# A change to a kernel

A Trainium2 kernel in Tile. Each change is traced through the code before it is run; then its result is given, and at the end why.

## The inputs

From the reference program:

~~~python
D_MODEL = 2048
BATCH = 1
SEQ = 512
DEPTH = 1
D_MIX = D_MODEL
ATTN_WIDTH = D_MIX // 2
CONV_WIDTH = D_MIX - ATTN_WIDTH
HEAD_DIM = 128
N_ATTN_HEADS = ATTN_WIDTH // HEAD_DIM
CONV_KERNEL = 31
Q_BLOCK = 128
RMS_EPS = 1e-6
LN_EPS = 1e-5
IN_SPLITS = [ATTN_WIDTH, 2 * ATTN_WIDTH, 3 * ATTN_WIDTH, 4 * ATTN_WIDTH,
             4 * ATTN_WIDTH + CONV_WIDTH, 4 * ATTN_WIDTH + 2 * CONV_WIDTH]
D_IN = 4 * ATTN_WIDTH + 3 * CONV_WIDTH
kernel_name = "hybrid_stickbreak_conformer_layer"
_drawn_inputs = setup_inputs
def setup_inputs(seed: int = 0) -> dict:
    key = jax.random.key(seed)
    ks = jax.random.split(key, 11)
    x = jax.random.normal(ks[0], (BATCH, SEQ, D_MODEL), jnp.float32)
    g_pre = 1.0 + 0.02 * jax.random.normal(ks[1], (D_MODEL,), jnp.float32)
    w_in = jax.random.normal(ks[2], (D_MODEL, D_IN), jnp.float32) * D_MODEL ** -0.5
    conv_w = jax.random.normal(ks[3], (CONV_KERNEL, 1, CONV_WIDTH), jnp.float32) * CONV_KERNEL ** -0.5
    conv_b = 0.02 * jax.random.normal(ks[4], (CONV_WIDTH,), jnp.float32)
    ln_g = 1.0 + 0.02 * jax.random.normal(ks[5], (CONV_WIDTH,), jnp.float32)
    ln_b = 0.02 * jax.random.normal(ks[6], (CONV_WIDTH,), jnp.float32)
    w_pw2 = jax.random.normal(ks[7], (CONV_WIDTH, CONV_WIDTH), jnp.float32) * CONV_WIDTH ** -0.5
    b_pw2 = 0.02 * jax.random.normal(ks[8], (CONV_WIDTH,), jnp.float32)
    w_out = jax.random.normal(ks[9], (D_MIX, D_MODEL), jnp.float32) * D_MIX ** -0.5
    g_post = 1.0 + 0.02 * jax.random.normal(ks[10], (D_MODEL,), jnp.float32)
    return {"x": x, "g_pre": g_pre, "w_in": w_in, "conv_w": conv_w, "conv_b": conv_b,
            "ln_g": ln_g, "ln_b": ln_b, "w_pw2": w_pw2, "b_pw2": b_pw2,
            "w_out": w_out, "g_post": g_post}
def setup_inputs(seed=0):
    import zlib
    import numpy as np
    out = dict(_drawn_inputs(seed))
    spreads = {}
    factors = {'conv_b': 2.804, 'ln_g': 4.752, 'ln_b': 5.604, 'b_pw2': 3.722, 'g_post': 4.055}
    for name, (base, spread) in spreads.items():
        noise = np.random.default_rng([zlib.crc32(name.encode()), seed]).standard_normal(out[name].shape)
        drawn = base * np.exp(spread * noise) if base else spread * noise
        out[name] = __import__('jax').numpy.asarray(drawn.astype(out[name].dtype))
    for name, factor in factors.items():
        out[name] = (out[name] * factor).astype(out[name].dtype)
    return out
~~~

## The kernel

This version passes the check below.

~~~python
import math
from collections import deque
from contextlib import ExitStack, nullcontext
from functools import partial
import concourse.bass as bass
import concourse.tile as tile
from concourse import mybir
from concourse._compat import with_exitstack
from concourse.masks import make_identity
F32 = mybir.dt.float32
F32R = mybir.dt.float32r
AF = mybir.ActivationFunctionType
ALU = mybir.AluOpType
P = 128
S = 512
D = 2048
KT = D // P
NT = S // P
WID = 1024
CT = WID // P
NH = 8
TAPS = 31
RMS_EPS = 1e-6
LN_EPS = 1e-5
QK_SCALE = 1.0 / math.sqrt(128.0)
LN_EXP = "natural_log_exp_and_others"
C_Q, C_K, C_V, C_ZA, C_U, C_G, C_ZC = (i * WID for i in range(7))
Z_OFF = {3: 0, 2: 512, 0: 896, 1: 1024}
A_OFF = {0: 0, 1: 512, 3: 896, 2: 1024}
ZW = 1280
SOFTMAX_TICKS, SPLIT_TICKS = 4, 2
LATER = 300
SUMS_FROM = 8
@with_exitstack
def hybrid_layer(
    ctx: ExitStack,
    tc: tile.TileContext,
    x: bass.AP,
    g_pre: bass.AP,
    w_in: bass.AP,
    conv_w: bass.AP,
    conv_b: bass.AP,
    ln_g: bass.AP,
    ln_b: bass.AP,
    w_pw2: bass.AP,
    b_pw2: bass.AP,
    w_out: bass.AP,
    g_post: bass.AP,
    out: bass.AP,
):
    nc = tc.nc
    xf = x.flatten_outer_dims()
    of = out.flatten_outer_dims()
    const = ctx.enter_context(tc.tile_pool(name="const", bufs=1))
    act8 = ctx.enter_context(tc.tile_pool(name="act8", bufs=8))
    raws = ctx.enter_context(tc.tile_pool(name="raws", bufs=2))
    his = ctx.enter_context(tc.tile_pool(name="his", bufs=2))
    los = ctx.enter_context(tc.tile_pool(name="los", bufs=2))
    t2p = ctx.enter_context(tc.tile_pool(name="t2p", bufs=32))
    small = ctx.enter_context(tc.tile_pool(name="small", bufs=4))
    dram = ctx.enter_context(tc.tile_pool(name="dram", bufs=1, space=bass.MemoryType.DRAM))
    mmp = ctx.enter_context(tc.tile_pool(name="mmp", bufs=4, space=bass.MemoryType.PSUM))
    start = ExitStack()
    trp = start.enter_context(tc.tile_pool(name="trp", bufs=4, space=bass.MemoryType.PSUM))
    early = start.enter_context(tc.tile_pool(name="early", bufs=1))
    att = ExitStack()
    def t2(name, dt=F32):
        return t2p.tile([P, S], dt, tag="t2", name=name)
    def late(name, dt=F32):
        return late_pool.tile([P, S], dt, tag="late", name=name)
    def mm(name):
        return mmp.tile([P, S], F32, tag="mm", name=name)
    def f32(ap):
        return ap.bitcast(F32)
    def split(hi, lo, src, scale=None):
        if scale is None:
            nc.scalar.activation(hi, src, AF.Copy)
            nc.vector.tensor_tensor(out=lo, in0=src, in1=f32(hi), op=ALU.subtract)
        else:
            nc.scalar.activation(hi, src, AF.Copy, scale=scale)
            nc.vector.scalar_tensor_tensor(
                out=lo, in0=src, scalar=scale, in1=f32(hi), op0=ALU.mult, op1=ALU.subtract
            )
    def rsqrt_table(y, v):
        nc.scalar.activation(y, v, AF.Ln)
        nc.scalar.activation(y, y, AF.Exp, scale=-0.5)
    def rsqrt_step(y, v, t):
        if v.shape[1] == 1:
            nc.vector.scalar_tensor_tensor(
                out=t, in0=y, scalar=v, in1=y, op0=ALU.mult, op1=ALU.mult
            )
        else:
            nc.vector.tensor_tensor(out=t, in0=y, in1=y, op=ALU.mult)
            nc.vector.tensor_tensor(out=t, in0=t, in1=v, op=ALU.mult)
        nc.vector.tensor_scalar(out=t, in0=t, scalar1=-0.5, scalar2=1.5, op0=ALU.mult, op1=ALU.add)
        nc.vector.tensor_tensor(out=y, in0=y, in1=t, op=ALU.mult)
    def rsqrt(y, v, t):
        rsqrt_table(y, v)
        rsqrt_step(y, v, t)
    nc.scalar.preload_act_table_set(LN_EXP)
    ident = const.tile([P, P], F32, name="ident")
    make_identity(nc, ident)
    mean_f = const.tile([P, 1], F32, name="mean_f")
    nc.gpsimd.memset(mean_f, 1.0 / WID)
    mean_w = const.tile([P, P], F32R, name="mean_w")
    nc.gpsimd.tensor_copy(mean_w, mean_f.to_broadcast([P, P]))
    xts = [[t2(f"x{m}_{j}") for j in range(4)] for m in range(NT)]
    def load_x(m, j):
        nc.sync.dma_start(xts[m][j], xf[m * P : (m + 1) * P, j * S : (j + 1) * S])
    h_hi = [act8.tile([P, 4, S], F32R, tag="act", name=f"h_hi{j}") for j in range(4)]
    h_lo = [act8.tile([P, 4, S], F32R, tag="act", name=f"h_lo{j}") for j in range(4)]
    g_rows = early.tile([KT, P], F32, name="g_rows")
    g_col = const.tile([P, KT], F32, name="g_col")
    def turn_g():
        ps = trp.tile([P, S], F32, tag="tr", name="g_ps")
        nc.tensor.transpose(ps[:, :KT], g_rows, ident[:KT, :KT])
        nc.vector.tensor_copy(g_col, ps[:, :KT])
    NV = TAPS + 4
    V_CB, V_LG, V_LB, V_PB = TAPS, TAPS + 1, TAPS + 2, TAPS + 3
    vec = const.tile([P, CT, NV], F32, name="vec")
    rows = early.tile([NV, WID], F32, name="rows")
    def load_vectors():
        nc.sync.dma_start(rows[0:TAPS, :], conv_w.rearrange("k o c -> (k o) c"))
        for i, src in ((V_CB, conv_b), (V_LG, ln_g), (V_LB, ln_b), (V_PB, b_pw2)):
            nc.sync.dma_start(rows[i : i + 1, :], src[None, :])
    def turn_vectors():
        ps = trp.tile([P, S], F32, tag="tr", name="vec_ps")
        for c in range(CT):
            nc.tensor.transpose(
                ps[:, c * NV : (c + 1) * NV], rows[:, c * P : (c + 1) * P], ident[:NV, :NV],
            )
        nc.vector.tensor_copy(
            vec, ps[:, : CT * NV].rearrange("p (c v) -> p c v", v=NV)
        )
    sums = [small.tile([P, 4], F32, tag="ss", name=f"ss{m}") for m in range(NT)]
    def square(m, j, eng=None):
        junk = t2(f"junk{m}_{j}")
        total = sums[m][:, j : j + 1]
        if eng is None:
            nc.scalar.activation(junk, xts[m][j], AF.Square, accum_out=total)
        else:
            eng.tensor_tensor_reduce(
                out=junk, in0=xts[m][j], in1=xts[m][j], scale=1.0, scalar=0.0,
                op0=ALU.mult, op1=ALU.add, accum_out=total,
            )
    roots = {}
    def root_table(m):
        v = small.tile([P, 1], F32, tag="v", name=f"v{m}")
        y = small.tile([P, 1], F32, tag="y", name=f"y{m}")
        nc.vector.reduce_sum(out=v, in_=sums[m], axis=mybir.AxisListType.X)
        nc.vector.tensor_scalar(
            out=v, in0=v, scalar1=1.0 / D, scalar2=RMS_EPS, op0=ALU.mult, op1=ALU.add
        )
        rsqrt_table(y, v)
        roots[m] = y, v
    def root(m):
        y, v = roots[m]
        rsqrt_step(y, v, small.tile([P, 1], F32, tag="t", name=f"t{m}"))
        return y
    whole = {}
    def turn_x(m, j):
        ps = trp.tile([P, S], F32, tag="tr", name=f"xT{m}_{j}")
        for i in range(4):
            cs = slice(i * P, (i + 1) * P)
            nc.tensor.transpose(ps[:, cs], xts[m][j][:, cs], ident)
        if m == 0:
            whole[j] = early.tile([P, 4, S], F32, tag="whole", bufs=3, name=f"xw{j}")
        src = ps.rearrange("p (i t) -> p i t", i=4)
        ms = slice(m * P, (m + 1) * P)
        hi, lo = h_hi[j][:, :, ms], h_lo[j][:, :, ms]
        nc.scalar.activation(hi, src, AF.Copy)
        nc.scalar.copy(whole[j][:, :, ms], src)
        nc.vector.tensor_tensor(out=lo, in0=src, in1=f32(hi), op=ALU.subtract)
    rbc = []
    def broadcast_roots():
        ps = trp.tile([P, S], F32, tag="tr", name="r_ps")
        for m in range(NT):
            wide = t2(f"rw{m}")[:, :P]
            nc.vector.tensor_copy(wide, roots[m][0].to_broadcast([P, P]))
            nc.tensor.transpose(ps[:, m * P : (m + 1) * P], wide, ident)
        rbc.append(t2("rbc"))
        nc.scalar.copy(rbc[0], ps)
    def norm(k):
        x = whole[k // 4][:, k % 4, :]
        nc.vector.scalar_tensor_tensor(
            out=x, in0=x, scalar=g_col[:, k : k + 1], in1=rbc[0], op0=ALU.mult, op1=ALU.mult
        )
        split(h_hi[k // 4][:, k % 4, :], h_lo[k // 4][:, k % 4, :], x)
    floor = [0]
    def stream(src, kn, name, ahead=2000):
        ahead = min(ahead, tc.cur_priority - floor[0])
        with tc.high_priority(offset=ahead) if ahead > 0 else nullcontext():
            raw, hi, lo = fetch(src, kn, name)
            split(hi, lo, raw)
        return hi, lo
    def fetch(src, kn, name):
        n = src.shape[1]
        raw = raws.tile([P, kn, n], F32, tag="raw", name=f"r_{name}")
        hi = his.tile([P, kn, n], F32R, tag="hi", name=f"h_{name}")
        lo = los.tile([P, kn, n], F32R, tag="lo", name=f"l_{name}")
        nc.sync.dma_start(raw, src.rearrange("(k p) c -> p k c", p=P))
        return raw, hi, lo
    steps = []
    latest = [None]
    class Step:
        def __init__(self, load, units):
            self.load, self.units = load, units
    def mm3(ps, w, a, first, last):
        (wh, wl), (ah, al) = w, a
        nc.tensor.matmul(ps, wh, ah, start=first, stop=False)
        nc.tensor.matmul(ps, wh, al, start=False, stop=False)
        latest[0] = nc.tensor.matmul(ps, wl, ah, start=False, stop=last).ins
    def h_at(k, lo=0, hi=S):
        return h_hi[k // 4][:, k % 4, lo:hi], h_lo[k // 4][:, k % 4, lo:hi]
    def pair(c0, post, name):
        ps = {}
        def unit(half, i):
            def go(w):
                hi, lo = w
                if half == 0:
                    ps[i] = mm(f"{name}_{i}")
                cs = slice(i * P, (i + 1) * P)
                for k in range(8):
                    mm3(
                        ps[i], (hi[:, k, cs], lo[:, k, cs]), h_at(half * 8 + k),
                        half == 0 and k == 0, half == 1 and k == 7,
                    )
                if half == 1:
                    post(i, ps[i])
            return go
        for half in range(2):
            src = w_in[half * 1024 : (half + 1) * 1024, c0 : c0 + 256]
            steps.append(Step(
                lambda src=src, half=half: stream(src, 8, f"{name}{half}"),
                [unit(half, 0), unit(half, 1)],
            ))
    bgq = deque()
    sig, conv = {}, {}
    def post_g(c):
        def post(i, ps):
            sig[c + i] = t2(f"sig{c + i}")
            nc.scalar.activation(sig[c + i], ps, AF.Sigmoid)
        return post
    def post_u(c):
        def post(i, ps):
            ct = c + i
            hg = hgp.tile([P, TAPS - 1 + S], F32, tag="hg", name=f"hg{ct}")
            nc.gpsimd.memset(hg[:, : TAPS - 1], 0.0)
            nc.vector.tensor_tensor(out=hg[:, TAPS - 1 :], in0=ps, in1=sig.pop(ct), op=ALU.mult)
            acc = t2(f"acc{ct}")
            conv[ct] = acc
            bgq.append(lambda: nc.vector.tensor_scalar(
                out=acc, in0=hg[:, 0:S], scalar1=vec[:, ct, 0:1],
                scalar2=vec[:, ct, V_CB : V_CB + 1], op0=ALU.mult, op1=ALU.add,
            ))
            for j in range(1, TAPS):
                bgq.append(lambda j=j: nc.vector.scalar_tensor_tensor(
                    out=acc, in0=hg[:, j : j + S], scalar=vec[:, ct, j : j + 1], in1=acc,
                    op0=ALU.mult, op1=ALU.add,
                ))
            bgq.append(lambda: add_to_sum(ct))
        return post
    s_hi, s_lo = {}, {}
    ln_sums = {}
    def add_to_sum(c):
        if c == 1:
            ln_sums[0] = t2("ln_sum")
            nc.gpsimd.tensor_tensor(out=ln_sums[0], in0=conv[0], in1=conv[1], op=ALU.add)
        elif c > 1:
            nc.gpsimd.tensor_tensor(out=ln_sums[0], in0=ln_sums[0], in1=conv[c], op=ALU.add)
    def mean_of(src, name):
        hi, lo = late(f"{name}_hi", F32R), late(f"{name}_lo", F32R)
        split(hi, lo, src)
        ps = op2.tile([P, S], F32, tag="o2", name=f"ln_{name}")
        nc.tensor.matmul(ps, mean_w, hi, start=True, stop=False)
        nc.tensor.matmul(ps, mean_w, lo, start=False, stop=True)
        return ps
    def layer_norm():
        mu = mean_of(ln_sums[0], "mu")
        yield
        sqs = [late(f"ln_sq{c}") for c in range(CT)]
        for c in range(CT):
            nc.vector.tensor_tensor(out=conv[c], in0=conv[c], in1=mu, op=ALU.subtract)
            nc.scalar.activation(sqs[c], conv[c], AF.Square)
            if c >= 2:
                eng = nc.gpsimd if c % 2 == 0 else nc.vector
                eng.tensor_tensor(out=sqs[c % 2], in0=sqs[c % 2], in1=sqs[c], op=ALU.add)
            yield
        nc.vector.tensor_tensor(out=sqs[0], in0=sqs[0], in1=sqs[1], op=ALU.add)
        var = mean_of(sqs[0], "var")
        v, y, t = late("ln_v"), late("ln_y"), late("ln_t")
        nc.vector.tensor_scalar_add(v, var, LN_EPS)
        tc.keep_in_program_order(nc.scalar.preload_act_table_set(LN_EXP))
        rsqrt(y, v, t)
        yield
        for c in range(CT):
            nc.vector.tensor_tensor(out=conv[c], in0=conv[c], in1=y, op=ALU.mult)
            nc.scalar.activation(
                conv[c], conv[c], AF.Silu, scale=vec[:, c, V_LG : V_LG + 1],
                bias=vec[:, c, V_LB : V_LB + 1],
            )
            yield
        for c in range(CT):
            s_hi[c], s_lo[c] = late(f"s_hi{c}", F32R), t2(f"s_lo{c}", F32R)
            split(s_hi[c], s_lo[c], conv[c])
            yield
    v_hi, v_lo, q_parts, k_parts, o_raw = {}, {}, {}, {}, {}
    heads_ready, ticks = deque(), [0]
    def v_src(chunk, kg):
        return w_in[kg * S : (kg + 1) * S, C_V + chunk * S : C_V + (chunk + 1) * S]
    def v_load(chunk, kg):
        return stream(v_src(chunk, kg), 4, f"v{chunk}{kg}")
    def v_block(chunk, kg, m, ps, w):
        hi, lo = w
        for i in range(4):
            k = kg * 4 + i
            ah, al = h_at(k, m * P, (m + 1) * P)
            first, last = k == 0, k == KT - 1
            nc.tensor.matmul(ps, ah, hi[:, i, :], start=first, stop=False)
            nc.tensor.matmul(ps, ah, lo[:, i, :], start=False, stop=False)
            nc.tensor.matmul(ps, al, hi[:, i, :], start=False, stop=last)
        if kg == 3:
            a, b = t2(f"v_hi{chunk}_{m}", F32R), t2(f"v_lo{chunk}_{m}", F32R)
            v_hi[chunk, m], v_lo[chunk, m] = a, b
            split(a, b, ps, scale=roots[m][0] if chunk == 0 else None)
    def values(chunk):
        ps = {}
        def unit(kg, ms):
            def go(w):
                for m in ms:
                    if kg == 0:
                        ps[m] = mm(f"v{chunk}_{m}")
                    v_block(chunk, kg, m, ps[m], w)
            return go
        for kg in range(4):
            steps.append(Step(
                lambda kg=kg: v_load(chunk, kg), [unit(kg, (0, 1)), unit(kg, (2, 3))]
            ))
    def post_q(h):
        def post(i, ps):
            a, b = t2(f"q_hi{h + i}", F32R), t2(f"q_lo{h + i}", F32R)
            q_parts[h + i] = a, b
            split(a, b, ps, scale=QK_SCALE)
        return post
    def post_k(h):
        def post(i, ps):
            a, b = t2(f"k_hi{h + i}", F32R), t2(f"k_lo{h + i}", F32R)
            k_parts[h + i] = a, b
            split(a, b, ps)
            heads_ready.append((h + i, ticks[0] + 2))
        return post
    def keep_past(t):
        for b in range(NT):
            o = Z_OFF[b] + b * P
            blk = t[:, o : o + P]
            nc.gpsimd.affine_select(
                out=blk, in_=blk, compare_op=ALU.is_gt, fill=0.0, base=0,
                pattern=[[-1, P]], channel_multiplier=1,
            )
    def attend(h):
        (qh, ql), (kh, kl) = q_parts.pop(h), k_parts.pop(h)
        chunk, hs = h // 4, slice((h % 4) * P, (h % 4 + 1) * P)
        z = zp.tile([P, 3 * S], F32, tag="z", name=f"z{h}")
        for b in (3, 2, 0, 1):
            w = (b + 1) * P
            ts = slice(b * P, (b + 1) * P)
            mm3(z[:, Z_OFF[b] : Z_OFF[b] + w], (qh[:, ts], ql[:, ts]), (kh[:, :w], kl[:, :w]),
                True, True)
        t1 = attp.tile([P, ZW], F32, tag="t1", name=f"t1_{h}")
        t3 = attp.tile([P, ZW], F32, tag="t3", name=f"t3_{h}")
        zz = z[:, :ZW]
        tc.keep_in_program_order(nc.scalar.preload_act_table_set(LN_EXP))
        nc.scalar.activation(t1, zz, AF.Abs)
        nc.scalar.activation(t1, t1, AF.Exp, scale=-1.0)
        nc.scalar.activation(t1, t1, AF.Ln, bias=1.0)
        nc.vector.scalar_tensor_tensor(
            out=t1, in0=zz, scalar=0.0, in1=t1, op0=ALU.max, op1=ALU.add
        )
        keep_past(t1)
        for b in range(NT):
            sl = slice(Z_OFF[b], Z_OFF[b] + (b + 1) * P)
            src = t1[:, sl][:, ::-1]
            nc.vector.tensor_tensor_scan(
                out=t3[:, sl][:, ::-1], data0=src, data1=src, initial=0.0,
                op0=ALU.add, op1=ALU.bypass,
            )
        nc.vector.tensor_tensor(out=t3, in0=zz, in1=t3, op=ALU.subtract)
        nc.scalar.activation(t3, t3, AF.Exp)
        keep_past(t3)
        yield
        aps = zp.tile([P, 3 * S], F32, tag="z", name=f"aT{h}")
        for sb in range(NT):
            for b in range(sb, NT):
                o = A_OFF[sb] + (b - sb) * P
                i = Z_OFF[b] + sb * P
                nc.tensor.transpose(aps[:, o : o + P], t3[:, i : i + P], ident)
        ah = attp.tile([P, ZW], F32R, tag="ah", name=f"ah{h}")
        al = attp.tile([P, ZW], F32R, tag="al", name=f"al{h}")
        split(ah, al, aps[:, :ZW])
        yield
        o_ps = op.tile([P, S], F32, tag="o", name=f"o_ps{h}")
        for sb in range(NT):
            w = (NT - sb) * P
            asl = slice(A_OFF[sb], A_OFF[sb] + w)
            mm3(o_ps[:, sb * P :], (v_hi[chunk, sb][:, hs], v_lo[chunk, sb][:, hs]),
                (ah[:, asl], al[:, asl]), sb == 0, sb == NT - 1)
        o_raw[h] = t2(f"o{h}")
        nc.scalar.copy(o_raw[h], o_ps)
        yield
    def attention():
        while True:
            while not heads_ready or ticks[0] < heads_ready[0][1]:
                yield
            h = heads_ready.popleft()[0]
            stages = attend(h)
            for wait in (SOFTMAX_TICKS, SPLIT_TICKS, 0):
                next(stages)
                for _ in range(wait):
                    yield
    def post_za(h):
        def post(i, ps):
            sz = t2(f"sz{h + i}")
            nc.scalar.activation(sz, ps, AF.Silu)
            o = o_raw[h + i]
            nc.gpsimd.tensor_tensor(out=o, in0=o, in1=sz, op=ALU.mult)
        return post
    szc = {}
    def post_zc(c):
        def post(i, ps):
            szc[c + i] = t2(f"szc{c + i}")
            nc.scalar.activation(szc[c + i], ps, AF.Silu)
        return post
    def pointwise(t):
        def unit(i):
            def go(w):
                hi, lo = w
                c = 2 * t + i
                ps = mm(f"pw{c}")
                cs = slice(i * P, (i + 1) * P)
                for k in range(CT):
                    mm3(ps, (hi[:, k, cs], lo[:, k, cs]), (s_hi[k], s_lo[k]), k == 0, k == CT - 1)
                yc = szc[c]
                nc.vector.scalar_tensor_tensor(
                    out=yc, in0=ps, scalar=vec[:, c, V_PB : V_PB + 1], in1=yc,
                    op0=ALU.add, op1=ALU.mult,
                )
            return go
        src = w_pw2[:, t * 256 : (t + 1) * 256]
        steps.append(Step(lambda: stream(src, 8, f"pw{t}"), [unit(0), unit(1)]))
    HT = S // 2
    form = {}
    partial_form = []
    def y_raw(k, half):
        t = o_raw[k] if k < CT else szc[k - CT]
        return t[:, half * HT : (half + 1) * HT]
    def make_form(q):
        hi = act8.tile([P, CT, HT], F32R, tag="act", name=f"f_hi{q}")
        lo = act8.tile([P, CT, HT], F32R, tag="act", name=f"f_lo{q}")
        form[q] = hi, lo
        tt = nc.vector.tensor_tensor
        plain = {1: (0, 0), 2: (CT, 0), 4: (CT, 1)}
        if q in plain:
            k0, half = plain[q]
            for k in range(CT):
                split(hi[:, k], lo[:, k], y_raw(k0 + k, half))
            return
        if q in (5, 7):
            partial_form[:] = [
                t2(f"form{q}_{j}").rearrange("p (i t) -> p i t", i=2) for j in range(4)
            ]
        for k in range(CT):
            f = partial_form[k // 2][:, k % 2]
            if q == 5:
                tt(out=f, in0=y_raw(k, 1), in1=y_raw(CT + k, 1), op=ALU.subtract)
            elif q == 6:
                tt(out=f, in0=f, in1=y_raw(k, 0), op=ALU.subtract)
            elif q == 3:
                tt(out=f, in0=f, in1=y_raw(CT + k, 0), op=ALU.add)
            else:
                tt(out=f, in0=y_raw(k, 0), in1=y_raw(k, 1), op=ALU.subtract)
            if k % 2:
                j = k // 2
                split(hi[:, k - 1 : k + 1], lo[:, k - 1 : k + 1], partial_form[j])
    yg, xr, gp = {}, {}, {}
    ssy = const.tile([P, NT, 4], F32, name="ssy")
    def load_final():
        for e in range(4):
            gp[e] = fin.tile([P, S], F32, tag="gp", bufs=4, name=f"gp{e}")
            nc.sync.dma_start(gp[e], g_post[e * S : (e + 1) * S].partition_broadcast(P))
    def load_residual(m):
        xr[m] = act8.tile([P, 4, S], F32, tag="act", name=f"xr{m}")
        nc.sync.dma_start(xr[m], xf[m * P : (m + 1) * P, :].rearrange("t (e c) -> t e c", e=4))
    SUMS = ((5, (0, 0), (0, 1)), (6, 5, (1, 1)), (4, 6, (1, 0)), (7, (0, 1), (1, 1)))
    PLAIN = {1: (0, 0), 3: (1, 1), 2: (1, 0)}
    ORDER = (1, 5, 6, 3, 2, 7, 4)
    w_sum = {}
    sumq = deque()
    def w_block(r, c, p, kg):
        rows = slice((r * 2 + kg) * S, (r * 2 + kg + 1) * S)
        cols = slice((2 * p + c) * S, (2 * p + c + 1) * S)
        return w_out[rows, cols].rearrange("(k p) c -> p k c", p=P)
    def plan_sums():
        for q, base, more in SUMS:
            for accumulate in (False, True):
                for p in range(2):
                    for kg in range(2):
                        def go(q=q, base=base, more=more, accumulate=accumulate, p=p, kg=kg):
                            if accumulate:
                                return nc.gpsimd.dma_start(
                                    w_sum[q, p, kg], w_block(*more, p, kg), accum_op=ALU.add
                                )
                            w_sum[q, p, kg] = dram.tile([P, 4, S], F32, name=f"ws{q}{p}{kg}")
                            return nc.gpsimd.dma_start(
                                w_sum[q, p, kg],
                                w_sum[base, p, kg] if isinstance(base, int)
                                else w_block(*base, p, kg),
                            )
                        sumq.append(go)
    plan_sums()
    turn = [0]
    def parts(name):
        turn[0] += 1
        if turn[0] % 3 == 0:
            return (
                fin.tile([P, 4, S], F32R, tag="hi", bufs=1, name=f"h_{name}"),
                fin.tile([P, 4, S], F32R, tag="lo", bufs=1, name=f"l_{name}"),
            )
        return (
            his.tile([P, 4, S], F32R, tag="hi", name=f"h_{name}"),
            los.tile([P, 4, S], F32R, tag="lo", name=f"l_{name}"),
        )
    def load_w(q, p, kg):
        name = f"w{q}{p}{kg}"
        n = ORDER.index(q)
        if (p, kg) == (1, 0) and n + 1 < len(ORDER):
            make_form(ORDER[n + 1])
        ahead = min(2000, tc.cur_priority - floor[0])
        with tc.high_priority(offset=ahead):
            raw = raws.tile([P, 4, S], F32, tag="raw", name=f"r_{name}")
            nc.sync.dma_start(raw, w_block(*PLAIN[q], p, kg) if q in PLAIN else w_sum[q, p, kg])
            hi, lo = parts(name)
            split(hi, lo, raw)
        return hi, lo
    banks = {}
    def keep(tag, m, e, name):
        yg[m, e] = t2(f"{name}{m}_{e}")
        return yg[m, e]
    def square_sum(m, e, src):
        junk = fin.tile([P, S], F32, tag="junk", bufs=1, name=f"jy{m}_{e}")
        nc.scalar.activation(junk, src, AF.Square, accum_out=ssy[:, m, e : e + 1])
    def product_done(q, p, i):
        m1, m2 = i, 2 + i
        a, b = banks.get(("a", p, i)), banks.get(("b", p, i))
        tt = nc.vector.tensor_tensor
        if q == 1:
            nc.scalar.copy(keep("s1", m1, 2 * p, "s1_"), a)
        elif q == 5:
            nc.scalar.copy(keep("t5", m2, 2 * p + 1, "t5_"), b)
        elif q == 6:
            nc.scalar.copy(keep("r", m1, 2 * p + 1, "r_"), a)
        elif q == 3:
            c12 = yg[m1, 2 * p + 1]
            tt(out=c12, in0=b, in1=c12, op=ALU.subtract)
            done(m1, 2 * p + 1)
        elif q == 2:
            c11 = yg[m1, 2 * p]
            tt(out=c11, in0=banks["c", p, i], in1=c11, op=ALU.add)
            done(m1, 2 * p)
        elif q == 7:
            c22 = yg[m2, 2 * p + 1]
            tt(out=c22, in0=c22, in1=a, op=ALU.subtract)
            done(m2, 2 * p + 1)
        else:
            e = 2 * p
            c21 = keep("c21", m2, e, "c21_")
            square_sum(m2, e, a)
            scaled = partial(nc.vector.tensor_tensor, out=c21, in0=a, in1=gp[e], op=ALU.mult)
            if p == 0:
                scaled()
                sum_most(m2)
                finish(m1, 2, lambda: None)
            else:
                with tc.manual_schedule(engines={mybir.EngineType.DVE}):
                    finish(m2, 2, scaled)
            return
        if q == 2 and p == 1:
            sum_most(m1)
    def done(m, e):
        square_sum(m, e, yg[m, e])
        nc.vector.tensor_tensor(out=yg[m, e], in0=yg[m, e], in1=gp[e], op=ALU.mult)
    def bank(q, p, i):
        which = {1: "a", 6: "a", 7: "a", 4: "a", 5: "b", 3: "b", 2: "c"}[q]
        if q in (1, 2, 5):
            pool, tag = (mmp, "mm") if q == 1 else (op2, "o2")
            banks[which, p, i] = pool.tile([P, S], F32, tag=tag, name=f"{which}{p}{i}")
        return banks[which, p, i]
    def product(q):
        first, last = q in (1, 2, 5), q in (4, 2, 3)
        def run(w, p, kg, i):
            if kg == 0:
                bank(q, p, i)
            ps = bank_of(q, p, i)
            hi, lo = w
            fh, fl = form[q]
            for k in range(4):
                kk = kg * 4 + k
                ts = slice(i * P, (i + 1) * P)
                st, en = first and kk == 0, kk == CT - 1
                nc.tensor.matmul(ps, fh[:, kk, ts], hi[:, k, :], start=st, stop=False, skip_group_check=True)
                nc.tensor.matmul(ps, fh[:, kk, ts], lo[:, k, :], start=False, stop=False, skip_group_check=True)
                nc.tensor.matmul(ps, fl[:, kk, ts], hi[:, k, :], start=False, stop=en, skip_group_check=True)
            if kg == 1:
                product_done(q, p, i)
            elif q == ORDER[0] and (p, i) == (0, 0):
                tc.keep_in_program_order(nc.scalar.preload_act_table_set(LN_EXP))
        def bank_of(q, p, i):
            which = {1: "a", 6: "a", 7: "a", 4: "a", 5: "b", 3: "b", 2: "c"}[q]
            return banks[which, p, i]
        held = []
        for p in range(2):
            for kg in range(2):
                if q == 4 and p == 1:
                    if kg == 0:
                        units = [lambda w: held.append(w)]
                    else:
                        def half(i):
                            def go(w):
                                run(held[0], 1, 0, i)
                                run(w, 1, 1, i)
                            return go
                        units = [half(0), half(1)]
                else:
                    units = [
                        lambda w, p=p, kg=kg, i=i: run(w, p, kg, i) for i in range(2)
                    ]
                if q == 4 and (p, kg) in ((0, 0), (0, 1)):
                    rest = units[1]
                    units[1] = lambda w, rest=rest, kg=kg: (rest(w), load_residual(2 * kg), load_residual(2 * kg + 1))
                steps.append(Step(lambda q=q, p=p, kg=kg: load_w(q, p, kg), units))
    most = {}
    def sum_most(m):
        v = const.tile([P, 1], F32, name=f"fv{m}")
        nc.vector.tensor_tensor(out=v, in0=ssy[:, m, 0:1], in1=ssy[:, m, 1:2], op=ALU.add)
        nc.vector.tensor_tensor(out=v, in0=v, in1=ssy[:, m, 3:4], op=ALU.add)
        nc.vector.tensor_scalar(
            out=v, in0=v, scalar1=1.0 / D, scalar2=RMS_EPS, op0=ALU.mult, op1=ALU.add
        )
        most[m] = v
    def finish(m, left, scaled):
        v = most[m]
        y = small.tile([P, 1], F32, tag="y", name=f"fy{m}")
        t = small.tile([P, 1], F32, tag="t", name=f"ft{m}")
        nc.vector.scalar_tensor_tensor(
            out=v, in0=ssy[:, m, left : left + 1], scalar=1.0 / D, in1=v, op0=ALU.mult, op1=ALU.add
        )
        scaled()
        rsqrt(y, v, t)
        for e in range(4):
            o = xr[m][:, e, :]
            if e == 1 or e == 3 and m < 3:
                nc.scalar.mul(yg[m, e], yg[m, e], y)
                nc.gpsimd.tensor_tensor(out=o, in0=yg[m, e], in1=o, op=ALU.add)
            else:
                nc.vector.scalar_tensor_tensor(
                    out=o, in0=yg[m, e], scalar=y, in1=o, op0=ALU.mult, op1=ALU.add
                )
            nc.sync.dma_start(of[m * P : (m + 1) * P, e * S : (e + 1) * S], o)
    def heads(t):
        pair(C_Q + t * 256, post_q(2 * t), f"q{t}")
        pair(C_K + t * 256, post_k(2 * t), f"k{t}")
    def gates_a(t):
        pair(C_ZA + t * 256, post_za(2 * t), f"za{t}")
    def gates_c(t):
        pair(C_ZC + t * 256, post_zc(2 * t), f"zc{t}")
    def conv_in(t):
        pair(C_G + t * 256, post_g(2 * t), f"g{t}")
        pair(C_U + t * 256, post_u(2 * t), f"u{t}")
    conv_in(0)
    heads(0)
    conv_in(1)
    heads(1)
    values(1)
    conv_in(2)
    heads(2)
    conv_in(3)
    heads(3)
    gates_a(0)
    gates_a(1)
    gates_c(0)
    gates_a(2)
    n_norm = len(steps)
    gates_c(1)
    gates_c(2)
    gates_c(3)
    gates_a(3)
    n_in = len(steps)
    for t in range(4):
        pointwise(t)
    n_pw = len(steps)
    for q in ORDER:
        product(q)
    ctx.enter_context(tc.manual_schedule(engines={mybir.EngineType.PE}))
    ps0 = [mm(f"v0_{m}") for m in range(NT)]
    with tc.manual_schedule(engines={mybir.EngineType.DVE, mybir.EngineType.Activation}):
        w0 = {}
        def load_w0(kg, eng=nc.sync):
            raw, hi, lo = (
                raws.tile([P, 4, S], F32, tag="raw", name=f"r_v0{kg}"),
                his.tile([P, 4, S], F32R, tag="hi", name=f"h_v0{kg}"),
                los.tile([P, 4, S], F32R, tag="lo", name=f"l_v0{kg}"),
            )
            w0[kg] = raw, hi, lo
            if kg == 0:
                for i in range(4):
                    eng.dma_start(raw[:, i], v_src(0, 0)[i * P : (i + 1) * P, :])
            else:
                eng.dma_start(raw, v_src(0, kg).rearrange("(k p) c -> p k c", p=P))
        def part(kg, i):
            raw, hi, lo = w0[kg]
            k = kg * 4 + i
            split(hi[:, i], lo[:, i], raw[:, i], g_col[:, k : k + 1])
        nc.sync.dma_start(g_rows, g_pre.rearrange("(k p) -> k p", p=P))
        load_x(0, 0)
        load_w0(0, nc.scalar)
        for m in range(1, NT):
            load_x(m, 0)
        for m in range(NT):
            load_x(m, 1)
        load_w0(1)
        for m in range(NT):
            load_x(m, 2)
        for m in range(NT):
            load_x(m, 3)
        floor[0] = tc.cur_priority
        turn_g()
        blocks = [(kg, m) for kg in range(4) for m in range(NT)]
        squares = {}
        for n, (j, m) in enumerate((j, m) for j in range(4) for m in range(NT)):
            squares.setdefault(n * 3 // 8, []).append((m, j, nc.vector if n % 2 else None))
        def turn_block(n):
            if n < len(blocks):
                kg, m = blocks[n]
                turn_x(m, kg)
        turn_block(0)
        for i in range(4):
            part(0, i)
        turn_block(1)
        normed = 0
        for n, (kg, m) in enumerate(blocks):
            if n == 6 + 2:
                broadcast_roots()
            turn_block(n + 2)
            v_block(0, kg, m, ps0[m], w0[kg][1:])
            if kg < 3:
                if m == 0 and kg > 0:
                    load_w0(kg + 1)
                for i in ((0,), (1, 2), (3,), ())[m]:
                    part(kg + 1, i)
            for sq in squares.get(n, ()):
                square(*sq)
            if n == 6:
                for other in range(NT):
                    root_table(other)
                for other in range(NT):
                    root(other)
            for _ in range((0, 0, 0, 0, 0, 0, 0, 0, 2, 2, 1, 1, 1, 2, 2, 2)[n]):
                norm(normed)
                normed += 1
        while normed < KT:
            norm(normed)
            normed += 1
    load_vectors()
    turn_vectors()
    start.close()
    zp = att.enter_context(tc.tile_pool(name="zp", bufs=1, space=bass.MemoryType.PSUM))
    op = att.enter_context(tc.tile_pool(name="op", bufs=1, space=bass.MemoryType.PSUM))
    attp = att.enter_context(tc.tile_pool(name="attp", bufs=1))
    hgp = att.enter_context(tc.tile_pool(name="hgp", bufs=2))
    heads_run = attention()
    def background(count, later):
        for _ in range(count):
            if bgq:
                tc.cur_priority += later
                bgq.popleft()()
                tc.cur_priority -= later
    loaded = {0: steps[0].load()}
    for n, step in enumerate(steps):
        if n == n_norm:
            att.close()
            op2 = ctx.enter_context(
                tc.tile_pool(name="op2", bufs=4, space=bass.MemoryType.PSUM)
            )
            late_stack = ExitStack()
            late_pool = late_stack.enter_context(tc.tile_pool(name="late", bufs=11))
            ln = layer_norm()
            bgq.extend([lambda: next(ln, None)] * (3 * CT + 3))
        if n == n_pw - 1:
            make_form(ORDER[0])
        if n == n_pw:
            late_stack.close()
            fin = ctx.enter_context(tc.tile_pool(name="fin", bufs=1))
            load_final()
        if n >= SUMS_FROM and sumq:
            tc.add_manual_dep(
                sumq.popleft()().ins, latest[0].name,
                mybir.DependencyInfo(mybir.DependencyClass.Sync, mybir.DependencyReason.DATA),
                reason="not before its step",
            )
        if n + 1 < len(steps):
            loaded[n + 1] = steps[n + 1].load()
        w = loaded.pop(n)
        for unit in step.units:
            unit(w)
            if n < n_norm:
                ticks[0] += 1
                next(heads_run)
                background(4, LATER)
            else:
                background(2, 0)
_INS = ["x", "g_pre", "w_in", "conv_w", "conv_b", "ln_g", "ln_b", "w_pw2", "b_pw2", "w_out", "g_post"]
_OUTS = [((1, 512, 2048), "float32")]
def kernel(**inputs):
    import numpy as _np
    import concourse.bacc as _bacc
    import concourse.tile as _tile
    from concourse import mybir as _mybir
    from concourse.bass_utils import run_bass_kernel_spmd as _run
    nc = _bacc.Bacc("TRN2", target_bir_lowering=False, num_devices=1)
    arrays, args = {}, []
    for name in _INS:
        a = _np.ascontiguousarray(inputs[name])
        arrays[f"in_{name}_dram"] = a
        args.append(nc.dram_tensor(f"in_{name}_dram", a.shape, _mybir.dt.from_np(a.dtype), kind="ExternalInput").ap())
    for i, (shape, dtype) in enumerate(_OUTS):
        dt = _mybir.dt.from_np(_np.dtype(dtype))
        args.append(nc.dram_tensor(f"out_{i}_dram", shape, dt, kind="ExternalOutput").ap())
    with _tile.TileContext(nc) as tc:
        hybrid_layer(tc, *args)
    r = _run(nc, [arrays], core_ids=[0])
    got = tuple(r.results[0][f"out_{i}_dram"] for i in range(len(_OUTS)))
    return got[0]
~~~

## The check

Each version is built for the chip and then run in the instruction-level simulator with its race detector on. The run must end, and the outputs must be finite and agree with the reference within bounds. A version can fail by a data race, a semaphore race, a deadlock, NaN or inf, wrong values, a read of memory that it has not written, or a refusal by the build. The simulator fills memory that was never written with NaN and refuses most reads of bytes that still belong to an earlier tile. Tile gives a tile its slot at its first write; tiles of one tag take their slots in the order in which the code first writes them, while other ready work may be reordered; a deadlock over slots is found when the kernel is built.

## Change 1, to the kernel above

~~~diff
--- before.py
+++ after.py
@@ -185,7 +185,9 @@
         nc.vector.scalar_tensor_tensor(
             out=x, in0=x, scalar=g_col[:, k : k + 1], in1=rbc[0], op0=ALU.mult, op1=ALU.mult
         )
-        split(h_hi[k // 4][:, k % 4, :], h_lo[k // 4][:, k % 4, :], x)
+        hi, lo = h_hi[k // 4][:, k % 4, :], h_lo[k // 4][:, k % 4, :]
+        nc.scalar.activation(hi, x, AF.Copy)
+        return lambda: nc.vector.tensor_tensor(out=lo, in0=x, in1=f32(hi), op=ALU.subtract)
     floor = [0]
     def stream(src, kn, name, ahead=2000):
         ahead = min(ahead, tc.cur_priority - floor[0])
@@ -745,7 +747,11 @@
         for i in range(4):
             part(0, i)
         turn_block(1)
-        normed = 0
+        normed = []
+        def norm_next():
+            normed.append(norm(len(normed)))
+            if len(normed) > 1:
+                normed[-2]()
         for n, (kg, m) in enumerate(blocks):
             if n == 6 + 2:
                 broadcast_roots()
@@ -764,11 +770,10 @@
                 for other in range(NT):
                     root(other)
             for _ in range((0, 0, 0, 0, 0, 0, 0, 0, 2, 2, 1, 1, 1, 2, 2, 2)[n]):
-                norm(normed)
-                normed += 1
-        while normed < KT:
-            norm(normed)
-            normed += 1
+                norm_next()
+        while len(normed) < KT:
+            norm_next()
+        normed[-1]()
     load_vectors()
     turn_vectors()
     start.close()
~~~

### Trace

1. The hunks, in order.
   - Hunk 1: `norm(k)` keeps the DVE `scalar_tensor_tensor` in place on `x = whole[k // 4][:, k % 4, :]` and the ACT copy into `hi`. The subtraction that writes `lo` becomes a returned lambda. Buffers: `early` tag `whole` (bufs=3), `h_hi`, `h_lo`.
   - Hunk 2: the counter `normed` becomes a list. `norm_next` appends `norm(len(normed))`, then calls the lambda before it, `normed[-2]()`.
   - Hunk 3: the loop and the tail call `norm_next()`, and one last `normed[-1]()` follows. No semaphore, shape or PSUM tag is altered.

2. Do all sixteen subtractions run, once each? Trip 1: `len(normed)` is 0, so norm(0) runs; the length becomes 1 and nothing is called. Trip 2: norm(1), then lambda 0. Trip 5: norm(4), then lambda 3. Trip 16: norm(15), then lambda 14. The tuple `(0, 0, 0, 0, 0, 0, 0, 0, 2, 2, 1, 1, 1, 2, 2, 2)` gives 13 trips and the `while` gives 3 more. `normed[-1]()` then calls lambda 15. The index `len(normed)` is evaluated before the append, so k runs 0 to 15. `hi`, `lo` and `x` are locals of each `norm` call, so no lambda sees another's names. The coverage is complete.

3. Are the operands legal, and written before they are read? The lambda is `in0=x, in1=f32(hi)`, all SBUF float32 views starting at partition 0, the form that `split` issued before. `x` is written by the DVE operation and `hi` by the ACT copy, both earlier in code than the lambda. DVE reading `hi` is a cross-engine dependency, and Tile puts the wait there. Nothing is wrong in the values.

4. Does the delay cross a reuse of a buffer? `h_lo[j]` and `h_hi[j]` are not rotated in this section. For k=3 the late subtraction writes `h_lo[0][:, 3, :]`. Its earlier readers are the PE products `v_block(0, 0, m, ...)` at n = 0..3, long past. The later readers come through `h_at` in the steps, after the last lambda. So `h_lo` is fine.

5. `whole` is rotated: `early.tile([P, 4, S], F32, tag="whole", bufs=3, name=f"xw{j}")` for four values of j. The first write of each is `nc.scalar.copy(whole[j][:, :, ms], src)` in `turn_x(0, j)`, block number 4j.
   - `turn_block(0)` runs before the loop: xw0.
   - `turn_block(n + 2)` at n = 2 is block 4: xw1.
   - At n = 6 it is block 8: xw2.
   - At n = 10 it is block 12: xw3, the fourth tile over three slots.

   So at n = 10 an ACT copy needs a slot that one of xw0, xw1, xw2 has released. A release depends on all accessors of the tile.

6. Which accessors of xw0 lie before n = 10? Before the change, n = 8 ran norms 0 and 1 and n = 9 ran norms 2 and 3, each with its subtraction, so xw0 was finished just before block 12. After the change, n = 8 issues norm 0, norm 1 and lambda 0. Then n = 9 issues norm 2, lambda 1, norm 3 and lambda 2. Lambda 3, which reads `xw0[:, 3, :]`, stays pending. It is called by the `norm_next()` at the end of n = 10, after norm(4). xw1 and xw2 serve norms 4 to 11, later still. Hence the xw3 copy must wait for lambda 3, which is issued after it.

7. Is that late release merely a delay, or a cycle? The body stands in `with tc.manual_schedule(engines={mybir.EngineType.DVE, mybir.EngineType.Activation})`, whose name and engine set say that DVE and ACT keep the written order. Trip n = 10 has `blocks[10]` = (kg 2, m 2). In written order:
   - `turn_block(12)`: PE transposes; ACT `hi` copy; ACT copy into xw3 (needs lambda 3); DVE `lo` subtraction, which needs only the ACT `hi` copy and PSUM and so proceeds.
   - `v_block(0, 2, 2, ...)`: PE only.
   - `if kg < 3`: m is 2, so the entry of `((0,), (1, 2), (3,), ())` is `(3,)` and `part(3, 3)` runs. That is `split` with a scale: ACT `activation(hi, src, AF.Copy, scale=scale)`, then a DVE `scalar_tensor_tensor` reading `in1=f32(hi)`.
   - `squares` has keys 0 to 5 only, so nothing is issued there.
   - One `norm_next()`: DVE norm(4), ACT copy, then DVE lambda 3.

8. Following the waits:
   - The ACT copy into xw3 waits for xw0's release, which waits for lambda 3 on DVE.
   - Lambda 3 stands on DVE behind the `lo` operation of `part(3, 3)`.
   - That operation waits for the ACT activation of `part(3, 3)`.
   - That activation stands on ACT behind the copy into xw3.

   The chain closes on itself. The Trainium skill's PSUM page calls the ScalarE and VectorE queues strict FIFO, so neither queue can step past its blocked instruction once this order is set.

9. Could a way round exist? Without `part(3, 3)`, norm(4) and lambda 3 could run on DVE while ACT waited, since lambda 3 needs only `hi` of norm 3, an ACT copy from n = 9. It would then be a stall only. But `part(3, 3)` stands between, by `for i in ((0,), (1, 2), (3,), ())[m]`. The other way round is a scheduler free to hoist lambda 3 on DVE. The definition of `manual_schedule` is not printed; with the order held, no such hoist exists. A fourth slot is excluded by `bufs=3`.

10. The remaining places. The other three `whole` tiles never need reuse, because xw3 is the last of the tag. `broadcast_roots()` at n = 8 still precedes norm(0), so `rbc[0]` exists. The `early` pool closes after `normed[-1]()` in code, so its last readers lie before `start.close()`.

11. Weighing. Values, coverage and operands hold. The one fault is slot order: xw3's first write precedes the last read of xw0 in written order, and a pair of ACT and DVE instructions between them locks the two queues against each other. It does not depend on timing, and a slot cycle of this kind is met while the kernel is built, before any value is computed. The forecast is a deadlock, with the remaining doubt resting on how strictly the two engines keep the written order.

Verdict before the run: it deadlocks (chance of passing: 7 in 100).

### Result

The version deadlocked.

~~~text
DeadlockException: Deadlock detected!
Tile xw3_529 (needed by I-531, InstTensorCopy from kernel.py::172) is waiting for a slot of tag 'whole' of pool 'early' (bufs=3); all of that tag's slots are held by xw0_174, xw1_257, xw2_370.
Tile r_u00_776 (needed by I-779, InstDMACopy from kernel.py::203) is waiting for a slot of tag 'raw' of pool 'raws' (bufs=2); all of that tag's slots are held by r_g01_720, r_v03_483.
Tile h_g01_721 (needed by I-724, InstActivation from kernel.py::77) is waiting for a slot of tag 'hi' of pool 'his' (bufs=2); all of that tag's slots are held by h_g00_715, h_v03_484.
If the tiles on a line above must be live at the same time, raise bufs= for their tag or give some of them another tag.
  line 842, in kernel: with _tile.TileContext(nc) as tc:
~~~

## Trying a fix

Step 8 found this fault: `xw3_529`, needed by I-531, waits for `xw0_174` among the three `whole` slots. `r_v03_483` and `h_v03_484`, held in the other lines, belong to its `part(3, 3)`. Lambda 3 must be issued, once, before `turn_block(12)`; the other delays can stay.

~~~diff
--- before.py
+++ after.py
@@ -756,4 +756,7 @@
             if n == 6 + 2:
                 broadcast_roots()
+            if n == 10:
+                normed[-1]()
+                normed[-1] = lambda: None
             turn_block(n + 2)
             v_block(0, kg, m, ps0[m], w0[kg][1:])
~~~

At n = 10 `normed` holds four entries, so lambda 3 runs before the first write of xw3, and all readers of xw0 precede that write. The placeholder keeps the count and makes the later `normed[-2]()` harmless, so sixteen subtractions still run once each. No other tile's last use moves past a slot reuse. The remaining risk is a second fault in the scheduling of the hoisted weight loads, which looks small. Chance of passing: 93 in 100.

The patched version passed the check.

The run confirms that issuing lambda 3 before block 12 removes the deadlock; the patched version was not run on a chip. It cures the fault for the check and gives up one delay, lambda 3 behind norm(4). `norm_next` could instead flush after norm(3), without the fixed `n == 10`.

## Why change 1 failed

A tile's slot is released only after all its accessors, and the next tile of the tag takes a slot at its first write. A wait on a release that is issued later closes a cycle when the releasing engine, in written order, first waits for the blocked one.

Before change 1, norm(3) issued its own subtraction at n = 9, so every access to xw0 stood before block 12. That `manual_schedule` keeps the written order of the two engines is inferred from its name and from the result, since its definition is not printed.

On a chip. The build stops while the instructions are being ordered, so no program exists and nothing reaches a chip.

The trace in hindsight. Steps 5 and 6 decided it, and they hold: the fourth tile at block 12, and lambda 3 still pending after n = 9. Step 7 is wrong that the `lo` subtraction of block 12 proceeds. The ACT copy into xw3 and this subtraction both read `ps`, and Tile puts accesses by two engines to one PSUM bank of a tensor in order, so the subtraction waits for the blocked copy. It stands on DVE ahead of lambda 3 and already closes the cycle. The chain through `part(3, 3)` in step 8 is a second link of the same kind, and step 9 is wrong that without it there would be only a stall. Steps 7 to 9 rested on the unprinted `manual_schedule`, as step 9 said. The result settles that lambda 3 was not moved ahead, and names the xw3 slot as forecast. It names neither the `lo` subtraction nor `part(3, 3)`, and the patched version, which moves lambda 3 ahead of both, does not test either link alone. Step 8's appeal to hardware FIFO queues was not needed, since the order is fixed while building.

To carry over. When a read of a rotating tile is deferred by one call, find the first write of the tile that needs its slot, and check that the deferred last read is issued before it wherever engines keep written order. Then look for an instruction between the two that makes the reader's engine wait on the writer's.
